# A change to a kernel

A Trainium2 kernel in raw Bass for eight cores. Each change is traced through the code before it is run; then its result is given, and at the end why.

## The inputs

From the reference program:

~~~python
D_MODEL = 1024
BATCH = 8
SEQ = 4096
DEPTH = 2
N_EVEN = (DEPTH + 1) // 2
N_ODD = DEPTH // 2
RMS_EPS = 1e-5
LN_EPS = 1e-5
D_FF = 4 * D_MODEL
GM_WIDTH = D_MODEL
GM_GROUPS = 8
GM_CH = GM_WIDTH // GM_GROUPS
GM_CHUNK = 128
SSM_D_INNER = D_MODEL
SSM_HEADDIM = 64
SSM_HEADS = SSM_D_INNER // SSM_HEADDIM
SSM_GROUPS = 4
SSM_STATE = 128
SSM_CONV = 4
SSD_CHUNK = 128
SSM_CONV_DIM = SSM_D_INNER + 2 * SSM_GROUPS * SSM_STATE
IN_EVEN = 2 * GM_WIDTH + SSM_D_INNER + SSM_CONV_DIM + SSM_HEADS
MIX_EVEN = GM_WIDTH + SSM_D_INNER
ATTN_HEADS = 16
ATTN_KV_HEADS = 2
ATTN_HEAD_DIM = 64
ATTN_WINDOW = 128
ATTN_BLOCK = ATTN_WINDOW
QKV_DIM = (ATTN_HEADS + 2 * ATTN_KV_HEADS) * ATTN_HEAD_DIM
kernel_name = "hybrid_gmlp_ssd_swa_sinks"
def setup_inputs(seed: int = 0) -> dict:
    key = jax.random.key(seed)
    ks = jax.random.split(key, 24)
    nrm = jax.random.normal
    f32 = jnp.float32
    dt0 = jnp.exp(jax.random.uniform(ks[10], (N_EVEN, SSM_HEADS), f32, np.log(1e-3), np.log(1e-1)))
    return {
        "x": nrm(ks[0], (BATCH, SEQ, D_MODEL), f32),
        "norm_mix_g": 1.0 + 0.02 * nrm(ks[1], (DEPTH, D_MODEL), f32),
        "norm_mlp_g": 1.0 + 0.02 * nrm(ks[2], (DEPTH, D_MODEL), f32),
        "final_norm_g": 1.0 + 0.02 * nrm(ks[3], (D_MODEL,), f32),
        "w_in_even": nrm(ks[4], (N_EVEN, D_MODEL, IN_EVEN), f32) * D_MODEL ** -0.5,
        "w_out_even": nrm(ks[5], (N_EVEN, MIX_EVEN, D_MODEL), f32) * MIX_EVEN ** -0.5,
        "gm_ln_g": 1.0 + 0.02 * nrm(ks[6], (N_EVEN, GM_WIDTH), f32),
        "gm_ln_b": 0.02 * nrm(ks[7], (N_EVEN, GM_WIDTH), f32),
        "gm_w_s": nrm(ks[8], (N_EVEN, GM_GROUPS, GM_CHUNK, GM_CHUNK), f32) * 0.5 * GM_CHUNK ** -0.5,
        "gm_b_s": 1.0 + 0.02 * nrm(ks[9], (N_EVEN, GM_GROUPS, GM_CHUNK), f32),
        "ssm_conv_w": nrm(ks[11], (N_EVEN, SSM_CONV, SSM_CONV_DIM), f32) * SSM_CONV ** -0.5,
        "ssm_conv_b": 0.02 * nrm(ks[12], (N_EVEN, SSM_CONV_DIM), f32),
        "ssm_dt_bias": dt0 + jnp.log(-jnp.expm1(-dt0)),
        "ssm_a_log": jnp.log(jax.random.uniform(ks[13], (N_EVEN, SSM_HEADS), f32, 1.0, 16.0)),
        "ssm_d": 1.0 + 0.1 * nrm(ks[14], (N_EVEN, SSM_HEADS), f32),
        "ssm_norm_g": 1.0 + 0.02 * nrm(ks[15], (N_EVEN, SSM_D_INNER), f32),
        "w_qkv": nrm(ks[16], (N_ODD, D_MODEL, QKV_DIM), f32) * D_MODEL ** -0.5,
        "b_qkv": 0.02 * nrm(ks[17], (N_ODD, QKV_DIM), f32),
        "w_o": nrm(ks[18], (N_ODD, ATTN_HEADS * ATTN_HEAD_DIM, D_MODEL), f32) * (ATTN_HEADS * ATTN_HEAD_DIM) ** -0.5,
        "b_o": 0.02 * nrm(ks[19], (N_ODD, D_MODEL), f32),
        "attn_sinks": 0.5 * nrm(ks[20], (N_ODD, ATTN_HEADS), f32),
        "w_up": nrm(ks[21], (DEPTH, D_MODEL, D_FF), f32) * D_MODEL ** -0.5,
        "w_down": nrm(ks[22], (DEPTH, D_FF, D_MODEL), f32) * D_FF ** -0.5,
    }
~~~

## The kernel

This version passes the check below. Parts that the changes do not touch are left out, as marked.

~~~python
import numpy as np
from contextlib import ExitStack
import concourse.bass as bass
import concourse.mybir as mybir
from concourse.bass_utils import run_bass_kernel_spmd
F32 = mybir.dt.float32
BF16 = mybir.dt.bfloat16
AF = mybir.ActivationFunctionType
ALU = mybir.AluOpType
AX = mybir.AxisListType
PP_GMIX0, PP_GMLP0, PP_GMIX1, PP_GMLP1 = 0, 8, 16, 24
PP_CONVW, PP_CONVB, PP_BQ, PP_BK, PP_NG, PP_LNG, PP_LNB = 32, 96, 112, 120, 121, 129, 137
NPP = 145
BC_GF, BC_BO, BC_BV, BC_DTB, BC_ALOG, BC_DSK, BC_SINK = 0, 1024, 2048, 2176, 2192, 2208, 2224
# ... lines 15 to 21 stand in the diff
    def __init__(self, nc, st, name, per, unit=1):
        self.sem = st.enter_context(nc.semaphore(name))
        self.per, self.unit, self.given = per, unit, 0
    def at(self, t, k=0):
        return self.sem, (t * self.per + k + 1) * self.unit
    def inc(self, t, k=0):
        assert self.given == t * self.per + k, (self.given, t, k)
        self.given += 1
        return self.sem, self.unit
# ... lines 31 to 41 left out
def plan():
    pts = []
    def add(name, side=0, first=(), last=()):
        pts.append([name, list(first), list(last), side])
    for oc in range(16):
        add("cv%d" % oc, 1 if oc >= 4 and oc not in (5, 8) else 0, [oc // 4] if oc % 4 == 0 else [], [oc // 4] if oc % 4 == 3 else [])
    for i in range(8):
        add("z%d" % i, 0, [M_Z + i // 4] if i % 4 == 0 else [], [M_Z + i // 4] if i % 4 == 3 else [])
    for i in range(8):
        add("u%d" % i, 0, [M_U + i // 4] if i % 4 == 0 else [], [M_U + i // 4] if i % 4 == 3 else [])
    for i in range(8):
        add("v%d" % i, 2 if i == 7 else 0, [M_V + i] if i < 2 else [], [M_V + i - 6] if i >= 6 else [])
    for g in range(8):
        add("gm%d" % g, 1 if g in (2, 5) else 0)
    for s in range(1, 5):
        for g in range(4):
            add("s%d%d" % (s, g), 0 if (s, g) in ((1, 0), (4, 3)) else 1)
    for tc in range(4):
        add("wo%d" % tc, 0, range(M_WOUT, M_WOUT + 4) if tc == 0 else [], range(M_WOUT, M_WOUT + 4) if tc == 3 else [])
    add("ab", 4)
    for u in range(64):
        b = mlp_unit(u)[1]
# ... lines 64 to 76 stand in the diff
        u += len(p[3])
    assert u == 64, u
    return pts
# ... lines 80 to 85 stand in the diff
SCALE_D = [4 * q + i for q in range(4) for i in range(2)]
SCALE_AT = {}
for b_ in SCALE_M:
    i_ = [i for i, p in enumerate(PTS) if b_ in p[1]][0] - 2
    SCALE_AT.setdefault(NAMES[i_] if i_ >= 0 else "start", []).append(b_)
TWICE_M = [M_WOUT, M_WOUT + 2] + [M_MLP + 4 * q + 2 + n for q in range(4) for n in range(2)] + [M_WO, M_WO + 1]
TWICE_D = [4 * q + 2 + n for q in range(4) for n in range(2)]
class Slots:
    def __init__(self, NT, nb, nw, twice):
        self.NT, self.nb, self.nw, self.twice = NT, nb, nw, twice
        self.casts, self.fills, self.keeps = [[] for _ in range(nw)], [[] for _ in range(nw)], [[] for _ in range(nw)]
        for i in range(NT * nb):
# ... lines 98 to 103 left out
    def is_kept(self, t, b):
        return t == (1 if b in self.twice else 0) and t + 1 < self.NT
    def slot(self, t, b):
        return (t * self.nb + b) % self.nw
    def cast(self, t, b):
        return self.casts[self.slot(t, b)].index((t, b))
    def fill(self, t, b):
        return self.fills[self.slot(t, b)].index((t, b))
    def keep(self, t, b):
        return self.keeps[self.slot(t, b)].index((t, b))
    def after(self, t, b):
        i = t * self.nb + b + self.nw
        return divmod(i, self.nb) if i < self.NT * self.nb else None
def norm_order(NT):
    seq = [("a", 0, c) for c in range(4)]
    for t in range(NT):
        seq += [("b", t, c) for c in range(4)] + [("c", t, c) for c in range(4)]
        if t + 1 < NT:
# ... lines 122 to 124 left out
def build(NT=8):
    nc = bass.Bass("TRN2", target_bir_lowering=False)
    st = ExitStack()
    nidx = norm_order(NT)
    slots_m = Slots(NT, NBM, NWM, TWICE_M)
    slots_d = Slots(NT, NBD, NWD, TWICE_D)
# ... lines 131 to 140 left out
    w_qkv_d = dram("w_qkv", [1024, 1280], F32, "ExternalInput")
# ... lines 142 to 148 left out
    wscr_m = dram("wscr_m", [NBM, 128, 4096], BF16, "Internal")
    wscr_d = dram("wscr_d", [NBD, 128, 4096], BF16, "Internal")
    def cut(ap2d):
        return ap2d.rearrange("(kc p) c -> p kc c", p=128)
    def mlp_blocks(l):
        out = []
        for q in range(4):
            for i in range(2):
                c = 1024 * q + 512 * i
                out.append(cut(w_up_d[l, :, c:c + 512]))
            for n in range(2):
                out.append(cut(w_down_d[l, 1024 * q:1024 * (q + 1), 512 * n:512 * (n + 1)]))
        return out
# ... lines 162 to 171 stand in the diff
    gain_m.update({b: 16 for b in (30, 31, 32)})
    h = [sb("h%d" % i, [128, 4, 1024], F32) for i in range(2)]
    yTm = sb("yTm", [128, 8, 512], BF16)
# ... lines 175 to 202 left out
    kT = sb("kT", [128, 640], BF16)
# ... lines 204 to 212 left out
    K = 1024
    SCR_BYTES = 60 * K
    scr = sb("scr", [128, SCR_BYTES // 2], BF16)
    def sview(off, shape, dt):
# ... lines 217 to 220 left out
        assert off % 4 == 0 and off + nb <= SCR_BYTES, (off, nb)
# ... lines 222 to 239 left out
    Eb = [yTm[:, 4 + 2 * i:6 + 2 * i, :].rearrange("p a b -> p (a b)").bitcast(F32) for i in range(2)]
# ... lines 241 to 243 left out
    qT = sview(0, [8, 512], BF16)
    aoT = sview(8 * K, [4, 8, 128], BF16)
# ... lines 246 to 256 left out
    def bank(b):
        return pairs[b // 2][:, (b % 2) * 512:(b % 2 + 1) * 512]
    def bank16(b):
        return pairs[b // 2][:].bitcast(BF16)[:, (b % 2) * 1024:(b % 2 + 1) * 1024]
    def ppc(c):
        return pp[:, c:c + 1]
# ... lines 263 to 285 left out
    gm_r = sig("gm_r", 1)
# ... lines 287 to 293 left out
    v_nyt = sig("v_nyt", 1)
    p_mu = [sig("p_mu%d" % i, 64) for i in range(2)]
    v_mu = [sig("v_mu0", 64), sig("v_mu1", 32)]
# ... lines 297 to 311 left out
    p_q = sig("p_q", 10)
# ... lines 313 to 316 left out
    p_wp = sig("p_wp", 8)
# ... lines 318 to 328 left out
    a_q = sig("a_q", 9)
    a_p = sig("a_p", 64)
    a_es = sig("a_es", 4)
    a_ao = sig("a_ao", 4)
# ... lines 333 to 350 left out
    v_v = sig("v_v", 1)
    v_mx = sig("v_mx", 32)
    v_nm = sig("v_nm", 32)
    v_pt = sig("v_pt", 32)
# ... lines 355 to 357 left out
    v_at = sig("v_at", 4)
    v_wp = sig("v_wp", 8)
# ... lines 360 to 366 left out
    g_bo = sig("g_bo", 4)
    def view_m(t, b):
        return ring_m[(t * NBM + b) % NWM][:, 0:8 * cols_m[b]].rearrange("p (k c) -> p k c", c=cols_m[b])
    def view_d(t, b):
        return ring_d[(t * NBD + b) % NWD][:].rearrange("p (k c) -> p k c", c=512)
    def ready_m(t, b):
        if t == 0 and b in SCALE_M:
            return m_scaled.at(SCALE_M.index(b))
        k = slots_m.slot(t, b)
        return m_cast[k].at(slots_m.cast(t, b)) if slots_m.is_cast(t, b) else m_fill[k].at(slots_m.fill(t, b))
    def ready_d(t, b):
        if t == 0 and b in SCALE_D:
            return d_scaled.at(SCALE_D.index(b))
# ... lines 380 to 385 left out
    def used_m(t, b):
        if b < M_V:
            return p_in.at(t, 4 * b + 3)
        if b < M_WOUT:
# ... lines 390 to 401 stand in the diff
    def heads(n):
        j, e = divmod(n % 8, 2)
        return n // 8, 8 * e + 2 * j, e
    def added(t, u, L):
        return v_mu[1].at(t, 8 * (u // 16) + u % 16 - 8) if L else v_mu[0].at(t, u)
    def hidden_free(t, u, L):
        q, r = divmod(u, 16)
        return a_hid[L].at(t, 8 * q + r) if r < 8 else added(t, u, L)
    def sync_program(sp):
# ... lines 411 to 418 left out
        def load_x(t, c):
            if c >= 2:
                sp.wait_ge(*v_ny.at(nidx["a", t, c - 2]))
# ... lines 422 to 431 left out
        def keep_m(t, b):
            if slots_m.is_kept(t, b):
                sp.wait_ge(*ready_m(t, b))
                k, n = slots_m.slot(t, b), 8 * cols_m[b]
# ... lines 436 to 441 left out
        def refill_m(t, b):
            nxt = slots_m.after(t, b)
            if nxt and not slots_m.is_cast(*nxt):
# ... lines 445 to 449 left out
                k, n = slots_m.slot(*nxt), 8 * cols_m[b2]
# ... lines 451 to 467 left out
        for t in range(NT):
# ... lines 469 to 490 left out
        for c in range(4):
            sp.wait_ge(*o_out[c].at(NT - 1))
    def pool_program(pool):
        pool.dma_start(out=view_m(0, 0), in_=blk_m[0]).then_inc(*m_cast[0].inc(0))
# ... lines 495 to 509 left out
        for b in range(1, NWM):
            pool.dma_start(out=view_m(0, b), in_=blk_m[b]).then_inc(*m_cast[b].inc(0))
# ... lines 512 to 521 left out
        def cast_m(t, b):
            nxt = slots_m.after(t, b)
            if nxt and slots_m.is_cast(*nxt):
# ... lines 525 to 527 left out
                pool.dma_start(out=view_m(*nxt), in_=blk_m[nxt[1]]).then_inc(*m_cast[slots_m.slot(*nxt)].inc(slots_m.cast(*nxt)))
# ... lines 529 to 535 left out
        def pt(t, name):
            for b in LAST[name]:
                cast_m(t, b)
            if t == 0 and name == "tl0":
                for b in range(NWD):
                    pool.dma_start(out=view_d(0, b), in_=blk_d[b]).then_inc(*d_cast[b].inc(0))
            if t:
                for u in SIDE[name]:
                    side(t - 1, u)
                if name == "tl4":
                    final(t - 1, 3)
# ... lines 547 to 552 left out
        def rsqrt(out, in_, n, eps):
            pool.tensor_scalar(out=in_, in0=in_, scalar1=eps, scalar2=None, op0=ALU.add).then_inc(*g_eps.inc(g_eps.given))
            pool.wait_ge(*g_eps.at(g_eps.given - 1))
            return pool.tensor_tensor(out=out, in0=in_, in1=mhalf[:, 0:n], op=ALU.pow)
        def norm_r(q, t, c):
            i = nidx[q, t, c]
            pool.wait_ge(*a_nsq.at(i))
            rsqrt(nrs[:, i % 4:i % 4 + 1], nss[:, i % 4:i % 4 + 1], 1, 1024.0 * EPS).then_inc(*g_nrs.inc(i))
# ... lines 561 to 566 left out
        for c in range(4):
            norm_r("a", 0, c)
        for t in range(NT):
            for name in NAMES:
# ... lines 571 to 574 left out
                elif name in ("wo1", "wo2", "wo3", "ab"):
                    norm_r("b", t, 3 if name == "ab" else int(name[2]) - 1)
                elif name in ("b60", "b62", "b63"):
                    norm_r("c", t, int(name[1:]) // 2 - 30 if name != "b63" else 2)
                elif name[0] == "g":
# ... lines 580 to 583 left out
                elif name[0] == "s":
# ... lines 585 to 604 left out
                elif name == "wo0":
                    groups_r(t, 3)
                elif name == "bd":
                    norm_r("c", t, 3)
                    if t == 0:
                        pool.wait_ge(*c_in[5].at(0))
                    for c in range(4):
                        pool.wait_ge(*v_ny.at(nidx["c", t, c]))
                        pool.tensor_tensor(out=h[t % 2][:, c, :], in0=h[t % 2][:, c, :], in1=bcv(BC_BO, 1024), op=ALU.add).then_inc(*g_bo.inc(t, c))
# ... lines 614 to 621 stand in the diff
                    pool.tensor_copy(out=vtok[:, 0, :], in_=vtok[:, 4, :]).then_inc(*g_kv.inc(t, 1))
                pt(t, name)
        for u in range(64):
            side(NT - 1, u)
        final(NT - 1, 3)
    def tensor_program(pe):
        pe.wait_ge(*set_pool.at(2))
        def norm_t(q, t, c, free=None):
            i = nidx[q, t, c]
            pe.wait_ge(*v_ny.at(i))
            if free:
                pe.wait_ge(*free)
            if i >= 2:
                pe.wait_ge(*v_nyt.at(i - 2))
            for j in range(8):
                m = pe.transpose(out=bank16(3 if q == "a" else 4 + i % 2)[:, j * 128:(j + 1) * 128], in_=ys[i % 2][:, j * 128:(j + 1) * 128], identity=ident_bf[:])
            m.then_inc(*p_nt.inc(i))
        def unit(t, u, L):
            q, blk, what = mlp_unit(u)
# ... lines 641 to 652 stand in the diff
            if u == mlp_first_unit(blk):
                pe.wait_ge(*ready)
            yT = yTd if L else yTm
            if u == 0:
                pe.wait_ge(*v_nyt.at(nidx["d" if L else "b", t, 3]))
# ... lines 658 to 664 left out
            m.then_inc(*p_mu[L].inc(t, u))
        def pt(t, name):
            if t:
                for u in SIDE[name]:
                    unit(t - 1, u, 1)
        for c in range(4):
            norm_t("a", 0, c, free=v_nyt.at(c - 1) if c else None)
        for t in range(NT):
            for oc in range(16):
                w = view_m(t, M_XBC + oc // 4)
                if oc % 4 == 0:
                    pe.wait_ge(*ready_m(t, M_XBC + oc // 4))
                if oc == 0:
                    pe.wait_ge(*v_nyt.at(nidx["a", t, 3]))
                if oc >= 4:
# ... lines 680 to 686 stand in the diff
                if oc == 10:
                    if t:
                        pe.wait_ge(*v_nyt.at(nidx["d", t - 1, 3]))
                    else:
                        pe.wait_ge(*set_dve.at(1))
                        pe.wait_ge(*v_nyt.at(nidx["a", 0, 3]))
                    for tc in range(4):
# ... lines 694 to 700 stand in the diff
                n, tc = divmod(i, 4)
                w = view_m(t, M_Z + n)
                if tc == 0:
                    pe.wait_ge(*ready_m(t, M_Z + n))
# ... lines 705 to 709 left out
                for k in range(8):
                    m = pe.matmul(bank(i % 4), lhsT=yTm[:, k, tc * 128:(tc + 1) * 128], rhs=w[:, k, :], start=k == 0, stop=k == 7)
# ... lines 712 to 722 left out
                elif i < 6:
# ... lines 724 to 740 left out
            for i in range(8):
                w = view_m(t, M_U + i // 4)
                if i % 4 == 0:
                    pe.wait_ge(*ready_m(t, M_U + i // 4))
                pe.wait_ge(*(a_z.at(t, 4 + i) if i < 4 else a_u.at(t, i - 4)))
                for k in range(8):
                    m = pe.matmul(bank(i % 4), lhsT=w[:, k, (i % 4) * 128:(i % 4 + 1) * 128], rhs=yTm[:, k, :], start=k == 0, stop=k == 7)
# ... lines 748 to 760 left out
            for i in range(8):
                tc, n = divmod(i, 2)
                w = view_m(t, M_V + n)
                if tc == 0:
                    pe.wait_ge(*ready_m(t, M_V + n))
                pe.wait_ge(*(a_u.at(t, 4 + i) if i < 4 else a_v.at(t, i - 4)))
                for k in range(8):
                    m = pe.matmul(bank(i % 4), lhsT=yTm[:, k, tc * 128:(tc + 1) * 128], rhs=w[:, k, :], start=k == 0, stop=k == 7)
# ... lines 769 to 845 left out
            for tc in range(4):
                for n in range(2):
                    if tc == 0:
                        for k in range(2):
                            pe.wait_ge(*ready_m(t, M_WOUT + 2 * n + k))
# ... lines 851 to 854 left out
                    elif i == 2:
                        pe.wait_ge(*v_t.at(t, 10))
                    elif i >= 3:
                        pe.wait_ge(*v_wo.at(t, i - 3))
                    pe.wait_ge(*v_mb.at(t, tc))
                    for k in range(16):
                        w = view_m(t, M_WOUT + 2 * n + k // 8)
# ... lines 862 to 866 left out
                if tc:
                    norm_t("b", t, tc - 1, free=v_pa.at(t, 3))
                pt(t, "wo%d" % tc)
            pt(t, "ab")
            norm_t("b", t, 3)
            for u in range(64):
                unit(t, u, 0)
                if u in (61, 63):
                    norm_t("c", t, (u - 61) // 2)
                pt(t, "b%d" % u)
            pt(t, "bc")
# ... lines 878 to 914 stand in the diff
                    cs = slice(tc * 128, (tc + 1) * 128)
# ... lines 916 to 923 stand in the diff
                if n >= 2:
                    i = n - 2
                    tc, hd, e = heads(i)
                    pe.wait_ge(*v_pt.at(t, i))
                    if i % 8 == 0:
                        pe.wait_ge(*(v_at.at(t, tc - 1) if tc else v_nyt.at(nidx["c", t, 3])))
                    for x in range(2):
                        for hf in range(2):
                            m = pe.matmul(pairs[2][:, (hd + x) * 64:(hd + x + 1) * 64], lhsT=PT[i % 2][:, 2 * x + hf, :], rhs=vtok[:, tc + hf, e * 64:(e + 1) * 64], start=hf == 0, stop=hf == 1)
                    m.then_inc(*p_pv.inc(t, i))
# ... lines 934 to 943 stand in the diff
                        pe.wait_ge(*v_nyt.at(nidx["a", t + 1, i // 8]))
                    for e in range(2):
                        for hf in range(2):
                            m = pe.transpose(out=bank16(2 + i % 2)[:, (2 * e + hf) * 128:(2 * e + hf + 1) * 128], in_=Pb[i % 2][:, e, hf * 128:(hf + 1) * 128], identity=ident_bf[:])
# ... lines 948 to 977 stand in the diff
            unit(NT - 1, u, 1)
    def scalar_program(act):
        act.wait_ge(*c_in[1].at(0))
        act.activation(out=aneg[:], in_=bcv(BC_ALOG, 16), func=AF.Exp).then_inc(*set_act.inc(0))
        def norm_sq(q, t, c):
            i = nidx[q, t, c]
            if q == "a":
                act.wait_ge(*(x_in[c % 2].at(t - 1, c // 2) if t else x0_in[c].at(0)))
                src = xs[c % 2] if t else h[0][:, c, :]
            else:
                act.wait_ge(*(v_wo.at(t, 2 * c + 1) if q == "b" else v_mu[0].at(t, 57 + 2 * c) if q == "c" else v_wp.at(t, 2 * c + 1)))
                src = h[t % 2][:, c, :]
            if i >= 2:
                act.wait_ge(*p_nt.at(i - 2))
            act.activation(out=ys[i % 2][:], in_=src, func=AF.Square, accum_out=nss[:, i % 4:i % 4 + 1]).then_inc(*a_nsq.inc(i))
        def unit(t, u, L):
            q, blk, what = mlp_unit(u)
            if what[0] == "up":
                bk = bank(6 + u % 2 if L else u % 4)
                if L:
                    act.wait_ge(*p_mu[1].at(t, u))
                    act.activation(out=bk, in_=bk, func=AF.Relu).then_inc(*a_rl.inc(t, 8 * q + what[1]))
                    act.wait_ge(*a_rl.at(t, 8 * q + what[1]))
                else:
                    act.wait_ge(*v_mu[0].at(t, u))
                act.activation(out=hid[:, what[1], :], in_=bk, func=AF.Square).then_inc(*a_hid[L].inc(t, 8 * q + what[1]))
            elif L and q == 3 and what[2] == 1:
                tc = what[1]
                act.wait_ge(*added(t, u, 1))
# ... lines 1007 to 1010 left out
        def pt(t, name):
            if t:
                for u in late + SIDE[name][:-1]:
                    unit(t - 1, u, 1)
                late[:] = SIDE[name][-1:]
        for c in range(4):
            norm_sq("a", 0, c)
        act.wait_ge(*set_dve.at(0))
        for t in range(NT):
            def conv_in(oc):
# ... lines 1021 to 1023 left out
                act.activation(out=acc[oc % 4], in_=bank(oc % 4), func=AF.Identity, bias=ppc(PP_CONVB + oc), scale=ppc(PP_CONVW + 48 + oc)).then_inc(*a_cv.inc(t, oc))
# ... lines 1025 to 1036 left out
            for i in range(8):
# ... lines 1038 to 1043 left out
                elif i < 6:
# ... lines 1045 to 1047 left out
            for i in range(8):
                if i == 0:
                    if t == 0:
                        act.wait_ge(*gm_r.at(7))
# ... lines 1052 to 1054 left out
                    act.activation(out=dts[:, 3, :], in_=dts[:, 2, :], func=AF.Ln, bias=1.0).then_inc(*a_dt.inc(t, 1))
# ... lines 1056 to 1069 left out
            def exps(tc, g):
# ... lines 1071 to 1076 left out
                for hh in range(4):
                    c = tc * 16 + 4 * g + hh
                    a = act.activation(out=Eb[g % 2][:, hh * 128:(hh + 1) * 128], in_=bank(1)[:, hh * 128:(hh + 1) * 128], func=AF.Exp, bias=dts[:, 10, c:c + 1])
# ... lines 1080 to 1109 left out
            for tc in range(4):
                if tc == 1:
                    normed(3)
                if tc:
                    norm_sq("b", t, tc - 1)
                pt(t, "wo%d" % tc)
            norm_sq("b", t, 3)
            pt(t, "ab")
            for u in range(64):
                unit(t, u, 0)
                if u in (59, 61, 63):
                    norm_sq("c", t, (u - 59) // 2)
                pt(t, "b%d" % u)
# ... lines 1123 to 1137 stand in the diff
                    sl = ast[:, tc % 2]
                    act.wait_ge(*v_nm.at(t, n))
                    if n >= 2:
                        act.wait_ge(*p_pt.at(t, n - 2))
                    for i in range(2):
                        act.activation(out=Pb[n % 2][:, i, :], in_=bank(n % 2)[:, i * 256:(i + 1) * 256], func=AF.Exp, bias=sl[:, 1, hd + i:hd + i + 1], scale=0.125, accum_out=sl[:, 2, hd + i:hd + i + 1]).then_inc(*a_p.inc(t, 2 * n + i))
# ... lines 1144 to 1147 left out
                if n >= 11 and n % 8 == 3:
                    tc = n // 8 - 1
                    act.wait_ge(*p_ao.at(t, tc))
# ... lines 1151 to 1163 stand in the diff
    def vector_program(dve):
        dve.wait_ge(*c_in[0].at(0))
        dve.wait_ge(*c_in[1].at(0))
# ... lines 1167 to 1175 left out
        for hd in range(16):
            dve.tensor_scalar(out=identD[:, hd, :], in0=ident_f, scalar1=bcv(BC_DSK + hd, 1), scalar2=None, op0=ALU.mult)
        def norm_y(q, t, c):
            i = nidx[q, t, c]
            src = xs[c % 2] if q == "a" and t else h[t % 2][:, c, :]
            dve.wait_ge(*g_nrs.at(i))
            dve.tensor_scalar(out=ys[i % 2][:], in0=src, scalar1=nrs[:, i % 4:i % 4 + 1], scalar2=None, op0=ALU.mult).then_inc(*v_ny.inc(i))
        def norm_e(q, t, c):
            i = nidx[q, t, c]
            dve.wait_ge(*p_nt.at(i))
            yT = yTd if q == "d" else yTm
            dve.tensor_copy(out=yT[:, :, c * 128:(c + 1) * 128], in_=bank16(3 if q == "a" else 4 + i % 2).rearrange("p (j t) -> p j t", t=128)).then_inc(*v_nyt.inc(i))
# ... lines 1188 to 1191 left out
        def scale_m(b):
            dve.wait_ge(*m_cast[b % NWM].at(b // NWM))
            scale(view_m(0, b), gain_m[b], m_scaled.inc(SCALE_M.index(b)))
        def scale_d(b):
            dve.wait_ge(*d_cast[b % NWD].at(b // NWD))
            scale(view_d(0, b), 24, d_scaled.inc(SCALE_D.index(b)))
# ... lines 1198 to 1200 left out
        def unit(t, u, L):
# ... lines 1202 to 1210 left out
            dve.wait_ge(*p_mu[L].at(t, u))
            if what[0] == "up":
                dve.tensor_scalar(out=bk, in0=bk, scalar1=0.0, scalar2=None, op0=ALU.max).then_inc(*v_mu[L].inc(t, u))
            else:
                if r == 8:
                    dve.wait_ge(*(added(t, 16 * q - 1, L) if q else v_wp.at(t, 7) if L else v_wo.at(t, 7)))
                hv = h[t % 2][:, what[1], what[2] * 512:(what[2] + 1) * 512]
                dve.tensor_tensor(out=hv, in0=bk, in1=hv, op=ALU.add).then_inc(*v_mu[L].inc(t, 8 * q + r - 8 if L else u))
# ... lines 1219 to 1221 left out
        def pt(t, name):
            if t == 0:
                for b in SCALE_AT.get(name, ()):
                    scale_m(b)
            if t == 1 and name == "cv0":
                scale_d(0)
            if t:
                for u in late + SIDE[name][:-1]:
                    unit(t - 1, u, 1)
                late[:] = SIDE[name][-1:]
                if name == "tl4":
                    final(t - 1, 3)
        for c in range(4):
            norm_y("a", 0, c)
            if c:
                norm_e("a", 0, c - 1)
        norm_e("a", 0, 3)
        pt(0, "start")
        for t in range(NT):
            for oc in range(16):
# ... lines 1242 to 1245 left out
                dve.tensor_tensor(out=a_[:, 0:3], in0=a_[:, 0:3], in1=corr[:, oc, :], op=ALU.add).then_inc(*v_cv.inc(t, 4 * oc))
                dve.tensor_copy(out=tails[:, oc, :], in_=bk[:, 509:512]).then_inc(*v_tl.inc(t, oc))
                for i in range(1, 4):
                    dve.wait_ge(*v_cv.at(t, 4 * oc + i - 1))
                    dve.scalar_tensor_tensor(out=a_[:, i:512], in0=bk[:, 0:512 - i], scalar=ppc(PP_CONVW + (3 - i) * 16 + oc), in1=a_[:, i:512], op0=ALU.mult, op1=ALU.add).then_inc(*v_cv.inc(t, 4 * oc + i))
# ... lines 1251 to 1255 left out
                if oc == 12:
                    dve.wait_ge(*p_dt.at(t))
                    dve.tensor_tensor(out=dts[:, 0, :].rearrange("p (c h) -> p c h", h=16), in0=bank(5)[:, 0:64].rearrange("p (c h) -> p c h", h=16), in1=bcv(BC_DTB, 16).unsqueeze(1).to_broadcast([128, 4, 16]), op=ALU.add).then_inc(*v_dt.inc(t, 0))
                if oc == 13:
# ... lines 1260 to 1265 stand in the diff
                def tap(k, n):
                    return pp[:, PP_CONVW + 16 * k:PP_CONVW + 16 * (k + 1)].unsqueeze(2).to_broadcast([128, 16, n])
                if i == 0:
# ... lines 1269 to 1272 left out
                if i == 1:
                    dve.wait_ge(*v_co.at(t, 1))
                    dve.tensor_tensor(out=corr[:, :, 0:2], in0=corr[:, :, 0:2], in1=corr1[:, :, 0:2], op=ALU.add).then_inc(*v_co.inc(t, 2))
                    dve.tensor_tensor(out=corr1[:, :, 2:3], in0=tails[:, :, 2:3], in1=tap(2, 1), op=ALU.mult).then_inc(*v_co.inc(t, 3))
                if i == 2:
                    dve.wait_ge(*v_co.at(t, 3))
                    dve.tensor_tensor(out=corr[:, :, 0:1], in0=corr[:, :, 0:1], in1=corr1[:, :, 2:3], op=ALU.add).then_inc(*v_co.inc(t, 4))
# ... lines 1280 to 1283 left out
                if t == 0 and i == 6:
                    dve.wait_ge(*c_in[3].at(0))
                    for g in range(8):
                        dve.wait_ge(*gm_rs.at(g | 3))
                        dve.scalar_tensor_tensor(out=gmR[:, g, :], in0=bank(6 + g // 4)[:, (g % 4) * 128:(g % 4 + 1) * 128], scalar=ppc(PP_LNB + g), in1=bs_f[:, g * 128:(g + 1) * 128], op0=ALU.mult, op1=ALU.add).then_inc(*gm_r.inc(g))
# ... lines 1289 to 1291 left out
            for i in range(8):
                if i == 0:
                    dve.wait_ge(*a_dt.at(t, 1))
                    dve.scalar_tensor_tensor(out=dts[:, 4, :], in0=dts[:, 0, :], scalar=0.0, in1=dts[:, 3, :], op0=ALU.max, op1=ALU.add).then_inc(*v_dt.inc(t, 2))
# ... lines 1296 to 1321 left out
            for i in range(8):
# ... lines 1323 to 1329 left out
                elif tc:
# ... lines 1331 to 1342 left out
            for g in range(8):
# ... lines 1344 to 1346 left out
                dve.scalar_tensor_tensor(out=acc[g % 2].rearrange("p (c t) -> p c t", t=128), in0=bank(4 + g % 2).rearrange("p (c t) -> p c t", t=128), scalar=ppc(PP_LNG + g), in1=gmR[:, g, :].unsqueeze(1).to_broadcast([128, 4, 128]), op0=ALU.mult, op1=ALU.add).then_inc(*v_gm.inc(t, g))
# ... lines 1348 to 1353 left out
            for s in range(1, 5):
                tc = s - 1
                y_ = t1[tc % 2]
                for g in range(4):
# ... lines 1358 to 1365 left out
                    if g == 2:
                        dve.wait_ge(*v_t.at(t, 3 * tc))
                        dve.wait_ge(*p_y.at(t, tc))
                        dve.tensor_tensor(out=y_, in0=pairs[1][:], in1=y_, op=ALU.add).then_inc(*v_t.inc(t, 3 * tc + 1))
                        dve.wait_ge(*v_t.at(t, 3 * tc + 1))
                        dve.tensor_tensor(out=y_, in0=y_, in1=sz[:, tc, :], op=ALU.mult).then_inc(*v_t.inc(t, 3 * tc + 2))
                    if g == 3:
                        dve.wait_ge(*p_s.at(t, tc))
                        dve.wait_ge(*g_pm.at(t, tc))
                        dve.tensor_tensor(out=prevT[:], in0=pairs[2][:], in1=prevT[:], op=ALU.add).then_inc(*v_pa.inc(t, tc))
# ... lines 1376 to 1380 left out
            for tc in range(4):
                if tc:
                    norm_y("b", t, tc - 1)
                for n in range(2):
                    dve.wait_ge(*p_wo.at(t, 2 * tc + n))
                    hv = h[t % 2][:, tc, n * 512:(n + 1) * 512]
                    dve.tensor_tensor(out=hv, in0=bank((0, 1, 3)[(2 * tc + n) % 3]), in1=hv, op=ALU.add).then_inc(*v_wo.inc(t, 2 * tc + n))
                    if tc == 1 and n == 1:
                        mixed(3)
                if tc:
                    norm_e("b", t, tc - 1)
                pt(t, "wo%d" % tc)
            norm_y("b", t, 3)
            pt(t, "ab")
            norm_e("b", t, 3)
            for u in range(64):
                unit(t, u, 0)
                if u in (60, 62):
                    norm_y("c", t, u // 2 - 30)
                if u == 62:
                    norm_e("c", t, 0)
                pt(t, "b%d" % u)
            norm_y("c", t, 2)
            norm_e("c", t, 1)
            pt(t, "bc")
            norm_y("c", t, 3)
# ... lines 1407 to 1419 stand in the diff
                    sl = ast[:, tc % 2]
                    dve.wait_ge(*p_sc.at(t, n))
                    dve.tensor_reduce(out=sl[:, 0, hd:hd + 2], in_=bank(n % 2).rearrange("p (e s) -> p e s", s=256), axis=AX.X, op=ALU.max).then_inc(*v_mx.inc(t, n))
                    dve.wait_ge(*v_mx.at(t, n))
                    dve.scalar_tensor_tensor(out=sl[:, 1, hd:hd + 2], in0=sl[:, 0, hd:hd + 2], scalar=-0.125, in1=negsink[:, hd:hd + 2], op0=ALU.mult, op1=ALU.min).then_inc(*v_nm.inc(t, n))
                if n >= 8 and n % 8 == 0:
                    tc = n // 8 - 1
                    dve.wait_ge(*v_nm.at(t, n - 1))
                    dve.tensor_tensor(out=ast[:, tc % 2, 3, :], in0=bcv(BC_SINK, 16), in1=ast[:, tc % 2, 1, :], op=ALU.add).then_inc(*v_sk.inc(t, tc))
                if 0 <= n - 1 < 32:
# ... lines 1430 to 1433 left out
                    dve.tensor_copy(out=PT[i % 2], in_=bank16(2 + i % 2)[:, 0:512].rearrange("p (a b) -> p a b", b=128)).then_inc(*v_pt.inc(t, i))
                if n >= 9 and n % 8 == 1:
# ... lines 1436 to 1438 left out
                    dve.wait_ge(*a_p.at(t, 16 * tc + 15))
                    dve.tensor_tensor(out=sl[:, 5, :], in0=sl[:, 4, :], in1=sl[:, 2, :], op=ALU.add).then_inc(*v_sm.inc(t, tc))
                    dve.wait_ge(*v_sm.at(t, tc))
                    dve.reciprocal(out=sl[:, 5, :], in_=sl[:, 5, :]).then_inc(*v_rc.inc(t, tc))
                    dve.wait_ge(*v_rc.at(t, tc))
                    dve.wait_ge(*p_pv.at(t, 8 * tc + 7))
# ... lines 1445 to 1468 stand in the diff
        for u in range(64):
            unit(NT - 1, u, 1)
        final(NT - 1, 3)
# ... lines 1472 to 1479 left out
def _host_inputs(inp):
    f = lambda k: np.ascontiguousarray(np.asarray(inp[k], dtype=np.float32))
    col = lambda v: np.ascontiguousarray(v.reshape(-1, 128).T)
    pairs = np.concatenate([np.arange(64) + 64 * hd for j in range(8) for hd in (j, j + 8)])
# ... lines 1484 to 1492 left out
    assert pp.shape == (128, NPP), pp.shape
# ... lines 1494 to 1497 left out
    assert bc.shape == (1, NBC), bc.shape
# ... lines 1499 to 1505 left out
def kernel(**inputs):
    x = np.asarray(inputs["x"], dtype=np.float32)
    shared = _host_inputs(inputs)
    nc = build(NT=8)
# ... lines 1510 to 1516 left out
~~~

## The check

Each version is built for the chip and then run in the instruction-level simulator with its race detector on. The run must end, and the outputs must be finite and agree with the reference within bounds. A version can fail by a data race, a semaphore race, a deadlock, NaN or inf, wrong values, a read of memory that it has not written, or a refusal by the build. The simulator fills memory that was never written with NaN and refuses most reads of bytes that still belong to an earlier tile.

## Change 1, to the kernel above

~~~diff
--- before.py
+++ after.py
@@ -15,7 +15,7 @@
 NBC = 2240
 EPS = 1e-5
 NEG = -1e30
-M_XBC, M_Z, M_U, M_V, M_WOUT, M_MLP, M_QKV, M_WO, NBM = 0, 4, 6, 8, 10, 14, 30, 33, 35
+M_XBC, M_Z, M_U, M_V, M_WOUT, M_MLP, M_KV, M_Q, M_WO, NBM = 0, 4, 6, 8, 10, 14, 30, 31, 33, 35
 NBD = 16
 NWM, NWD = 4, 2
 class Sig:
@@ -64,13 +64,18 @@
         add("b%d" % u, 0, [M_MLP + b] if u == mlp_first_unit(b) else [], [M_MLP + b] if u == mlp_last_unit(b) else [])
     add("bc", 2)
     add("bd", 2)
-    for i in range(8):
-        add("q%d" % i, 0, [M_QKV + i // 4] if i % 4 == 0 else [], [M_QKV + i // 4] if i % 4 == 3 else [])
-    add("kv", 0, [M_QKV + 2], [M_QKV + 2])
+    def q(i):
+        add("q%d" % i, 0, [M_Q + i // 4] if i % 4 == 0 else [], [M_Q + i // 4] if i % 4 == 3 else [])
+    add("kv", 0, [M_KV], [M_KV])
+    q(0)
+    q(1)
     for n in range(34):
-        add("at%d" % n, 1 if n < 32 and n % 4 else 0)
+        tl = n >= 13 and n % 8 in (5, 6)
+        add("at%d" % n, 0 if n < 7 or tl else 2 if n == 32 else 1, [M_WO, M_WO + 1] if n == 13 else [])
+        if n < 6:
+            q(n + 2)
     for i in range(5):
-        add("tl%d" % i, 1 if i < 4 else 0, [M_WO, M_WO + 1] if i == 0 else [], [M_WO, M_WO + 1] if i == 3 else [])
+        add("tl%d" % i, (2, 2, 0, 2, 0)[i], [], [M_WO, M_WO + 1] if i == 2 else [])
     u = 0
     for p in pts:
         p[3] = list(range(u, u + p[3]))
@@ -80,6 +85,9 @@
 PTS = plan()
 NAMES = [p[0] for p in PTS]
 SIDE = {p[0]: p[3] for p in PTS}
+NEXT_Q = SIDE["at7"][0]
+NEXT_WO = [SIDE[n][0] for n in ("at15", "at23", "at31", "tl3")]
+assert all(u % 2 == 0 for u in NEXT_WO + [NEXT_Q])
 FIRST = {p[0]: p[1] for p in PTS}
 LAST = {p[0]: p[2] for p in PTS}
 SCALE_M = sorted(list(range(0, 10)) + [11, 13] + [M_MLP + 4 * q + i for q in range(4) for i in range(2)] + [30, 31, 32])
@@ -162,10 +170,10 @@
     blk_m = [cut(w_in_d[:, c:c + 512]) for c in (3072, 3584, 4096, 4608, 2048, 2560, 0, 512, 1024, 1536)]
     blk_m += [cut(w_out_d[1024 * k:1024 * (k + 1), 512 * n:512 * (n + 1)]) for n in range(2) for k in range(2)]
     blk_m += mlp_blocks(0)
-    blk_m += [cut(w_qkv_d[:, 0:512]), cut(w_qkv_d[:, 512:1024]), cut(w_qkv_d[:, 1024:1280])]
+    blk_m += [cut(w_qkv_d[:, 1024:1280]), cut(w_qkv_d[:, 0:512]), cut(w_qkv_d[:, 512:1024])]
     blk_m += [cut(w_o_d[:, 512 * n:512 * (n + 1)]) for n in range(2)]
     blk_d = mlp_blocks(1)
-    cols_m = [512] * 32 + [256, 512, 512]
+    cols_m = [512] * 30 + [256] + [512] * 4
     gain_m = {b: 0 for b in range(10)}
     gain_m.update({11: 32, 13: 32})
     gain_m.update({M_MLP + b: 8 for b in SCALE_D})
@@ -390,12 +398,12 @@
             return p_in.at(t, 38 + b - M_V)
         if b < M_MLP:
             return p_wo.at(t, 6 + (b - M_WOUT) // 2)
-        if b < M_QKV:
+        if b < M_KV:
             return p_mu[0].at(t, mlp_last_unit(b - M_MLP))
-        if b < M_QKV + 2:
-            return p_q.at(t, 4 * (b - M_QKV) + 3)
-        if b == M_QKV + 2:
-            return p_q.at(t, 9)
+        if b == M_KV:
+            return p_q.at(t, 1)
+        if b < M_WO:
+            return p_q.at(t, 2 + 4 * (b - M_Q) + 3)
         return p_wp.at(t, 6 + b - M_WO)
     def used_d(t, b):
         return p_mu[1].at(t, mlp_last_unit(b))
@@ -614,8 +622,8 @@
                 elif name[:2] == "at" and int(name[2:]) % 8 == 4:
                     if t + 1 < NT:
                         norm_r("a", t + 1, int(name[2:]) // 8)
-                elif name[:2] == "tl" and name != "tl0":
-                    norm_r("d", t, int(name[2]) - 1)
+                elif name in ("at32", "tl0", "tl1", "tl4"):
+                    norm_r("d", t, ("at32", "tl0", "tl1", "tl4").index(name))
                 if name == "tl0":
                     pool.wait_ge(*p_pv.at(t, 31))
                     pool.tensor_copy(out=kT[:, 0:128], in_=kT[:, 512:640]).then_inc(*g_kv.inc(t, 0))
@@ -641,12 +649,14 @@
             r = u % 16
             if L:
                 w, ready, bk = view_d(t, blk), ready_d(t, blk), bank(6 + u % 2)
-                if u >= 2:
+                if t + 1 < NT and u - u % 2 == NEXT_Q:
+                    pe.wait_ge(*a_q.at(t + 1, 7 + u % 2))
+                elif t + 1 < NT and u - u % 2 in NEXT_WO:
+                    pe.wait_ge(*v_wp.at(t + 1, 2 * NEXT_WO.index(u - u % 2) + u % 2))
+                elif u >= 2:
                     pe.wait_ge(*hidden_free(t, u - 2, 1))
-                elif t:
-                    pe.wait_ge(*added(t - 1, 62 + u, 1))
-                elif u == 0:
-                    pe.wait_ge(*gm_r.at(7))
+                else:
+                    pe.wait_ge(*(added(t - 1, 62 + u, 1) if t else v_wp.at(0, 6 + u)))
             else:
                 w, ready, bk = view_m(t, M_MLP + blk), ready_m(t, M_MLP + blk), bank(u % 4)
                 pe.wait_ge(*(hidden_free(t, u - 4, 0) if u >= 4 else v_wo.at(t, 7)))
@@ -680,7 +690,7 @@
                     pe.wait_ge(*v_cv.at(t, 4 * (oc - 4) + 3))
                     pe.wait_ge(*v_tl.at(t, oc - 4))
                 elif t:
-                    pe.wait_ge(*v_wp.at(t - 1, 4 + oc))
+                    pe.wait_ge(*(a_p.at(t - 1, 61), a_p.at(t - 1, 63), v_pt.at(t - 1, 30), a_ao.at(t - 1, 3))[oc])
                 for k in range(8):
                     m = pe.matmul(bank(oc % 4), lhsT=w[:, k, (oc % 4) * 128:(oc % 4 + 1) * 128], rhs=yTm[:, k, :], start=k == 0, stop=k == 7)
                 m.then_inc(*p_in.inc(t, oc))
@@ -694,7 +704,7 @@
                         for k in range(8):
                             m = pe.matmul(bank(5)[:, tc * 16:(tc + 1) * 16], lhsT=yTm[:, k, tc * 128:(tc + 1) * 128], rhs=wdt[:, k, :], start=k == 0, stop=k == 7)
                     m.then_inc(*p_dt.inc(t))
-                if t and oc == 1:
+                if t and oc == 2:
                     norm_t("d", t - 1, 3)
                 pt(t, "cv%d" % oc)
             for i in range(8):
@@ -878,37 +888,52 @@
             norm_t("c", t, 2)
             pt(t, "bd")
             norm_t("c", t, 3)
-            for i in range(8):
-                w = view_m(t, M_QKV + i // 4)
-                if i % 4 == 0:
-                    pe.wait_ge(*ready_m(t, M_QKV + i // 4))
-                if i == 0:
-                    pe.wait_ge(*v_nyt.at(nidx["c", t, 3]))
-                pe.wait_ge(*(v_mu[0].at(t, 60 + i) if i < 4 else a_q.at(t, i - 4)))
-                for k in range(8):
-                    m = pe.matmul(bank(i % 4), lhsT=w[:, k, (i % 4) * 128:(i % 4 + 1) * 128], rhs=yTm[:, k, :], start=k == 0, stop=k == 7)
-                m.then_inc(*p_q.inc(t, i))
-                pt(t, "q%d" % i)
-            w = view_m(t, M_QKV + 2)
-            pe.wait_ge(*ready_m(t, M_QKV + 2))
-            pe.wait_ge(*a_q.at(t, 4))
+            w = view_m(t, M_KV)
+            pe.wait_ge(*ready_m(t, M_KV))
+            pe.wait_ge(*v_nyt.at(nidx["c", t, 3]))
+            pe.wait_ge(*v_mu[0].at(t, 60))
             for k in range(8):
                 m = pe.matmul(bank(0), lhsT=w[:, k, 0:128], rhs=yTm[:, k, :], start=k == 0, stop=k == 7)
-            m.then_inc(*p_q.inc(t, 8))
-            pe.wait_ge(*a_q.at(t, 5))
+            m.then_inc(*p_q.inc(t, 0))
+            pe.wait_ge(*v_mu[0].at(t, 61))
             for tc in range(4):
                 for k in range(8):
                     m = pe.matmul(bank(1)[:, tc * 128:(tc + 1) * 128], lhsT=yTm[:, k, tc * 128:(tc + 1) * 128], rhs=w[:, k, 128:256], start=k == 0, stop=k == 7)
-            m.then_inc(*p_q.inc(t, 9))
+            m.then_inc(*p_q.inc(t, 1))
             pt(t, "kv")
+            def query(i):
+                w = view_m(t, M_Q + i // 4)
+                if i % 4 == 0:
+                    pe.wait_ge(*ready_m(t, M_Q + i // 4))
+                if i >= 2:
+                    pe.wait_ge(*a_q.at(t, i - 1))
+                else:
+                    pe.wait_ge(*(hidden_free(t - 1, NEXT_Q - 2 + i, 1) if t else gm_r.at(7)))
+                for k in range(8):
+                    m = pe.matmul(bank(6 + i % 2), lhsT=w[:, k, (i % 4) * 128:(i % 4 + 1) * 128], rhs=yTm[:, k, :], start=k == 0, stop=k == 7)
+                m.then_inc(*p_q.inc(t, 2 + i))
+                pt(t, "q%d" % i)
+            def project(tc, n):
+                w = view_m(t, M_WO + n)
+                if tc == 0:
+                    pe.wait_ge(*ready_m(t, M_WO + n))
+                if n == 0:
+                    pe.wait_ge(*a_ao.at(t, tc))
+                if t:
+                    pe.wait_ge(*hidden_free(t - 1, NEXT_WO[tc] - 2 + n, 1))
+                else:
+                    pe.wait_ge(*(v_wp.at(0, 2 * (tc - 1) + n) if tc else a_q.at(0, 7 + n)))
+                for k in range(8):
+                    m = pe.matmul(bank(6 + n), lhsT=aoT[:, tc, k, :], rhs=w[:, k, :], start=k == 0, stop=k == 7)
+                m.then_inc(*p_wp.inc(t, 2 * tc + n))
             def heads_t(tc):
                 pe.wait_ge(*v_at.at(t, tc))
                 pe.wait_ge(*v_pt.at(t, 8 * tc + 9 if tc < 3 else 31))
                 for j in range(8):
                     m = pe.transpose(out=bank16(3)[:, j * 128:(j + 1) * 128], in_=attn[tc % 2][:, j * 128:(j + 1) * 128], identity=ident_bf[:])
                 m.then_inc(*p_ao.inc(t, tc))
-            pe.wait_ge(*a_q.at(t, 8))
-            pe.wait_ge(*v_v.at(t))
+            query(0)
+            query(1)
             for n in range(34):
                 if n < 32:
                     tc, hd, e = heads(n)
@@ -916,8 +941,12 @@
                     bk = bank(n % 2)
                     if n >= 2:
                         pe.wait_ge(*a_p.at(t, 2 * (n - 2) + 1))
+                    else:
+                        pe.wait_ge(*(v_v.at(t) if n else a_q.at(t, 0)))
                     mk = maskb0 if t == 0 and tc == 0 else maskb
                     pe.matmul(bk.rearrange("p (a b) -> p a b", b=256), lhsT=ident_bf[:], rhs=mk[:].unsqueeze(1).to_broadcast([128, 2, 256]), start=True, stop=False)
+                    if tc == 0:
+                        pe.wait_ge(*a_q.at(t, hd - 8 * e + 2))
                     for i in range(2):
                         m = pe.matmul(bk[:, i * 256:(i + 1) * 256], lhsT=qT[64 * e:64 * e + 64, hd - 8 * e + i, cs], rhs=kT[64 * e:64 * e + 64, tc * 128:tc * 128 + 256], start=False, stop=i == 1)
                     m.then_inc(*p_sc.inc(t, n))
@@ -934,10 +963,7 @@
                 if 0 <= n - 1 < 32:
                     i = n - 1
                     pe.wait_ge(*a_p.at(t, 2 * i + 1))
-                    if i >= 2:
-                        pe.wait_ge(*v_pt.at(t, i - 2))
-                    else:
-                        pe.wait_ge(*a_q.at(t, 6 + i))
+                    pe.wait_ge(*(v_pt.at(t, i - 2) if i >= 2 else v_mu[0].at(t, 62 + i)))
                     if i % 8 == 3 and i > 8:
                         pe.wait_ge(*a_ao.at(t, i // 8 - 1))
                     if i % 8 == 7 and t + 1 < NT:
@@ -948,30 +974,21 @@
                     m.then_inc(*p_pt.inc(t, i))
                 if n >= 11 and n % 8 == 3:
                     heads_t(n // 8 - 1)
+                if n >= 13 and n % 8 in (5, 6):
+                    project(n // 8 - 1, n % 8 - 5)
                 if n % 8 == 7 and t + 1 < NT:
                     norm_t("a", t + 1, n // 8, free=v_pt.at(t, n - 2))
                 pt(t, "at%d" % n)
+                if n < 6:
+                    query(n + 2)
             for i in range(5):
-                if i < 4:
-                    for n in range(2):
-                        if i == 0:
-                            pe.wait_ge(*ready_m(t, M_WO + n))
-                        w = view_m(t, M_WO + n)
-                        x = 2 * i + n
-                        pe.wait_ge(*a_ao.at(t, i))
-                        if x < 2:
-                            pe.wait_ge(*a_p.at(t, 2 * (30 + x) + 1))
-                        elif x < 4:
-                            pe.wait_ge(*(v_pt.at(t, 31) if x == 2 else a_ao.at(t, 3)))
-                        else:
-                            pe.wait_ge(*v_wp.at(t, x - 4))
-                        for k in range(8):
-                            m = pe.matmul(bank(x % 4), lhsT=aoT[:, i, k, :], rhs=w[:, k, :], start=k == 0, stop=k == 7)
-                        m.then_inc(*p_wp.inc(t, x))
                 if i == 0:
                     heads_t(3)
-                if i >= 2:
-                    norm_t("d", t, i - 2, free=v_at.at(t, 3))
+                if i == 2:
+                    project(3, 0)
+                    project(3, 1)
+                if 1 <= i <= 3:
+                    norm_t("d", t, i - 1, free=v_at.at(t, 3))
                 pt(t, "tl%d" % i)
         norm_t("d", NT - 1, 3)
         for u in range(64):
@@ -1123,15 +1140,17 @@
             pt(t, "bc")
             norm_sq("c", t, 3)
             pt(t, "bd")
-            for i in range(8):
-                act.wait_ge(*p_q.at(t, i))
-                act.activation(out=qT[:, i, :], in_=bank(i % 4), func=AF.Identity, bias=ppc(PP_BQ + i)).then_inc(*a_q.inc(t, i))
-                pt(t, "q%d" % i)
-            act.wait_ge(*p_q.at(t, 8))
+            act.wait_ge(*p_q.at(t, 0))
             if t:
                 act.wait_ge(*g_kv.at(t - 1, 0))
-            act.activation(out=kT[:, 128:640], in_=bank(0), func=AF.Identity, bias=ppc(PP_BK)).then_inc(*a_q.inc(t, 8))
+            act.activation(out=kT[:, 128:640], in_=bank(0), func=AF.Identity, bias=ppc(PP_BK)).then_inc(*a_q.inc(t, 0))
             pt(t, "kv")
+            def query(i):
+                act.wait_ge(*p_q.at(t, 2 + i))
+                act.activation(out=qT[:, i, :], in_=bank(6 + i % 2), func=AF.Identity, bias=ppc(PP_BQ + i)).then_inc(*a_q.inc(t, 1 + i))
+                pt(t, "q%d" % i)
+            query(0)
+            query(1)
             for n in range(34):
                 if n < 32:
                     tc, hd, _ = heads(n)
@@ -1151,13 +1170,19 @@
                     act.activation(out=aoT[:, tc, :, :], in_=bank16(3).rearrange("p (j t) -> p j t", t=128), func=AF.Copy).then_inc(*a_ao.inc(t, tc))
                 if n % 8 == 4 and t + 1 < NT:
                     norm_sq("a", t + 1, n // 8)
+                if n in (30, 33):
+                    norm_sq("d", t, n // 33)
                 pt(t, "at%d" % n)
+                if n < 6:
+                    query(n + 2)
             for i in range(5):
                 if i == 0:
                     act.wait_ge(*p_ao.at(t, 3))
                     act.activation(out=aoT[:, 3, :, :], in_=bank16(3).rearrange("p (j t) -> p j t", t=128), func=AF.Copy).then_inc(*a_ao.inc(t, 3))
-                if i:
-                    norm_sq("d", t, i - 1)
+                if i == 1:
+                    norm_sq("d", t, 2)
+                if i == 4:
+                    norm_sq("d", t, 3)
                 pt(t, "tl%d" % i)
         for u in late + list(range(64)):
             unit(NT - 1, u, 1)
@@ -1260,6 +1285,8 @@
                     dve.wait_ge(*v_dt.at(t, 0))
                     dve.scalar_tensor_tensor(out=dts[:, 1, :], in0=dts[:, 0, :], scalar=-1.0, in1=dts[:, 0, :], op0=ALU.mult, op1=ALU.max).then_inc(*v_dt.inc(t, 1))
                 if t and oc == 0:
+                    norm_y("d", t - 1, 3)
+                if t and oc == 2:
                     norm_e("d", t - 1, 3)
                 pt(t, "cv%d" % oc)
             for i in range(8):
@@ -1407,13 +1434,19 @@
             norm_e("c", t, 2)
             pt(t, "bd")
             norm_e("c", t, 3)
-            for i in range(8):
-                pt(t, "q%d" % i)
-            dve.wait_ge(*p_q.at(t, 9))
+            dve.wait_ge(*p_q.at(t, 1))
             if t:
                 dve.wait_ge(*g_kv.at(t - 1, 1))
             dve.tensor_tensor(out=vtok[:, 1:5, :], in0=bank(1).rearrange("p (c d) -> p c d", d=128), in1=bcv(BC_BV, 128).unsqueeze(1).to_broadcast([128, 4, 128]), op=ALU.add).then_inc(*v_v.inc(t))
             pt(t, "kv")
+            pt(t, "q0")
+            pt(t, "q1")
+            def project(tc, n):
+                dve.wait_ge(*p_wp.at(t, 2 * tc + n))
+                if n == 0:
+                    dve.wait_ge(*g_bo.at(t, tc))
+                hv = h[t % 2][:, tc, n * 512:(n + 1) * 512]
+                dve.tensor_tensor(out=hv, in0=bank(6 + n), in1=hv, op=ALU.add).then_inc(*v_wp.inc(t, 2 * tc + n))
             for n in range(34):
                 if n < 32:
                     tc, hd, _ = heads(n)
@@ -1445,24 +1478,30 @@
                     if tc >= 2:
                         dve.wait_ge(*p_ao.at(t, tc - 2))
                     dve.tensor_tensor(out=hs(attn[tc % 2]), in0=hs(pairs[2][:]), in1=bc16(sl[:, 5, :]), op=ALU.mult).then_inc(*v_at.inc(t, tc))
+                if n >= 14 and n % 8 in (6, 7):
+                    project(n // 8 - 1, n % 8 - 6)
                 if n % 8 == 6 and t + 1 < NT:
                     norm_y("a", t + 1, n // 8)
                 if n % 8 == 7 and t + 1 < NT:
                     norm_e("a", t + 1, n // 8)
+                if n == 33:
+                    norm_y("d", t, 0)
                 pt(t, "at%d" % n)
+                if n < 6:
+                    pt(t, "q%d" % (n + 2))
             for i in range(5):
-                if i < 4:
-                    for n in range(2):
-                        dve.wait_ge(*p_wp.at(t, 2 * i + n))
-                        if n == 0:
-                            dve.wait_ge(*g_bo.at(t, i))
-                        hv = h[t % 2][:, i, n * 512:(n + 1) * 512]
-                        dve.tensor_tensor(out=hv, in0=bank((2 * i + n) % 4), in1=hv, op=ALU.add).then_inc(*v_wp.inc(t, 2 * i + n))
-                if i >= 2:
-                    norm_e("d", t, i - 2)
-                if i:
-                    norm_y("d", t, i - 1)
+                if i == 0:
+                    norm_y("d", t, 1)
+                if i == 2:
+                    norm_y("d", t, 2)
+                if 2 <= i <= 3:
+                    project(3, i - 2)
+                if 1 <= i <= 3:
+                    if t and i == 1:
+                        dve.wait_ge(*p_mu[1].at(t - 1, 55))
+                    norm_e("d", t, i - 1)
                 pt(t, "tl%d" % i)
+        norm_y("d", NT - 1, 3)
         norm_e("d", NT - 1, 3)
         if NT == 1:
             scale_d(0)
~~~

### Trace

1. Hunks in order.
- Constants: KV becomes block 30, Q blocks 31 and 32, WO 33 and 34.
- `plan()`: `kv` goes first, the queries are spread over at0..at5, and the side counts of `at*` and `tl*` change.
- `NEXT_Q` and `NEXT_WO` are new side-unit indices.
- `blk_m` and `cols_m` are reordered. `used_m` gets new `p_q` indices.
- Pool: `norm_r("d")` moves to at32, tl0, tl1, tl4.
- PE `unit`: new waits for banks 6/7. PE cv: new waits for banks 0 to 3. `norm_t("d",3)` moves to cv2.
- PE attention: kv in banks 0/1, `query` and `project` in banks 6/7, and a new tail.
- ACT: kT first, then `query`; `norm_sq("d")` at n=30, n=33, tl1, tl4.
- DVE: `norm_y("d",3)` at cv0, `norm_e` at cv2, `project` at n%8 in (6,7) and at tl2/tl3, with d norms moved.

2. Side counts. cv gives 10, v7 2, gm 2, s 14, ab 4: 32 in all. bc and bd make 36. For at7..at33 there are 27 points, less six zero points (13, 14, 21, 22, 29, 30), with one extra at at32: 22. The tail gives 6. The total is 64, so the assert holds. The numbering is at7..12 = 36..41, at15..20 = 42..47, at23..28 = 48..53, at31 = 54, at32 = 55,56, at33 = 57, tl0 = 58,59, tl1 = 60,61, tl2 = none, tl3 = 62,63. Hence `NEXT_Q` = 36 and `NEXT_WO` = [42, 48, 54, 62], all even.

3. Weight blocks. `cols_m` has 30+1+4 = 35 entries, with 256 columns at block 30, matching `w_qkv_d[:, 1024:1280]`. `used_m`: KV gives `p_q` 1, Q0 gives 5 and Q1 gives 9, which are queries 3 and 7. Block 32 is scaled two points before q4, at q3; its cast follows block 28, long used. Gains 30, 31, 32 still name the three qkv blocks. This closes.

4. Scores. Is qT ready for each head pair? n=0 waits `a_q` 2 (queries 0 and 1). n=2 waits `a_q.at(t, 2 + 2)`, which is query 3, issued after at1. n=6 waits `a_q` 8, query 7, issued after at5. The ACT order (at1 then query 3) needs only scores 1 from PE, so no loop forms. kT is covered by `a_q` 0 at n=0, and vtok by `v_v` at n=1, before the first PV at n=2. Closed.

5. Banks 0 to 3. Bank 0 and bank 1 for k and v wait for `v_mu[0]` 60 and 61. PT transposes 0 and 1 in banks 2 and 3 wait for 62 and 63. In the next tile, cv0..cv3 wait for `a_p` 61, `a_p` 63, `v_pt` 30 and `a_ao` 3: the last readers of scores 30, scores 31, PT 30 and the head transpose. The dropped `v_wp` wait also covered PE's aoT reads. The Trainium skill's TensorE page says that matmuls start and complete in program order, so `p_in` still implies them.

6. Banks 6 and 7. Query i≥2 waits `a_q` i-1, which is query i-2. Queries 0 and 1 wait for units 34 and 35. Units 36 and 37 wait for `a_q` 7 and 8. Projections 0 to 2 follow units 40/41, 46/47 and 52/53, and units 42/43, 48/49 and 54/55 wait for the matching `v_wp`. Bank ownership is sound. Whether each of these waits can be met is a separate matter: DVE postpones its last unit of a point.

7. DVE's postponement: `for u in late + SIDE[name][:-1]: unit(t - 1, u, 1)` and then `late[:] = SIDE[name][-1:]`. For projection 0: unit 41 belongs to at12 and is postponed to the end of at13. PE needs it for `project(0,1)` at n=14. DVE's at13 needs nothing from PE's at14, so this closes. Projections 1 and 2 have the same form, with 47 flushed at at21 and 53 at at29.

8. yTd overwrite. Units of t-1 read yTd last at unit 55. DVE waits `p_mu[1].at(t - 1, 55)` before `norm_e("d",t,0)`. Closed.

9. d norms up to tl1. `norm_sq` d0 at n=30 needs `v_wp` 1 and `p_nt` of a2 (n=23). d1 at n=33 needs `v_wp` 3 and `p_nt` of a3 (n=31). Pool at at32 and tl0 follows, then DVE `norm_y` d0 at n=33 and d1 at tl0. PE tl1 transposes d0, and ACT's d2 at tl1 can proceed. No cycle so far.

10. Tail at t=1, DVE. At tl0 `late` holds 57, so DVE runs 57 and 58 and keeps 59. At tl1: `norm_e` d0, then 59 and 60, keeping 61. At tl2, in code order: `norm_y("d", t, 2)`, `project(3, 0)`, `norm_e("d", t, i - 1)` with i-1 = 1, and only then `pt(t, "tl2")`, where `SIDE["tl2"]` is empty and `late` = [61] is flushed.

11. Tail at t=1, PE. At tl1: `norm_t` d0, then units 60 (waits for 58, met) and 61 (waits for 59, met at DVE's tl1). At tl2, `project(3, 0)` waits `hidden_free(0, 60, 1)`, met at DVE's tl1. `project(3, 1)` waits `hidden_free(0, 62 - 2 + 1, 1)`. Here 61 = 16·3+13, so r=13 and the result is `added(0, 61, 1)` = `v_mu[1].at(0, 29)`, value 30. The only increment with that index is DVE's unit 61, `v_mu[L].inc(t, 8 * q + r - 8 ...)` = 29. After both projections, PE reaches `norm_t("d", 1, 1)`, which increments `p_nt` for d1.

12. Can DVE reach unit 61? Its `norm_e("d", 1, 1)` first waits `p_nt.at(nidx["d", 1, 1])`. That increment stands behind PE's `project(3, 1)`, which waits for unit 61, which stands behind this same `norm_e`. Could another engine or an earlier count release it? `p_nt` counts in index order (`Sig.inc` asserts it), and only PE increments it. `v_mu[1]` is incremented in order by DVE's unit calls alone. Neither wait has another source, so PE and DVE block each other whatever the timing.

13. Does tile 0 escape? With t=0, `project(3, 1)` waits `v_wp.at(0, 5)`, which DVE gives at n=31, and no side units exist. Tile 0 passes its tail; the cycle first closes in tile 1.

14. cv2's `norm_t` d3 needs `norm_y` d3 from DVE's cv0, which depends on PE's cv0, ACT's tl4 and cv0, and Pool's tl4: no cycle. `sync_program` and the Pool side work are partly left out, and nothing printed there can supply unit 61. No race or bad value was found earlier.

15. The ranked finding is one certain fault: at tl2 of tile 1, PE waits in `project(3, 1)` for `v_mu[1]` unit 61, while DVE waits in `norm_e("d", 1, 1)` for the `p_nt` that PE issues afterwards. The forecast is a deadlock.

Verdict before the run: it deadlocks (chance of passing: 3 in 100).

### Result

The version deadlocked.

~~~text
DeadlockException: Deadlock detected!
simulate(): machine quiescent with 5 timeline(s) still parked — deadlock:
  Core 0: PE waits for DVE, DVE waits for PE.
  Core 0: PE is stuck at I-5783 (EventSemaphore, just before kernel.py:927): v_mu1 (Sem153) is 29 and must be >= 30. DVE I-33223 (TensorTensor, kernel.py:1243) would add 1, but comes 3 instructions after I-33220, where DVE is stuck; 226 more instructions would add to it.
  Core 0: DVE is stuck at I-33220 (EventSemaphore, just before kernel.py:1212): p_nt (Sem148) is 33 and must be >= 34. PE I-5802 (Matmult, kernel.py:645) would add 1, but comes 19 instructions after I-5783, where PE is stuck; 94 more instructions would add to it.
  Core 0: ACT is stuck at I-26774 (EventSemaphore, just before kernel.py:1026): v_mu1 (Sem153) is 29 and must be >= 30. DVE I-33223 (TensorTensor, kernel.py:1243) would add 1, but comes 3 instructions after I-33220, where DVE is stuck; 226 more instructions would add to it.
  Core 0: PL is stuck at I-39390 (EventSemaphore, just before kernel.py:562): a_fs (Sem191) is 2 and must be >= 3. ACT I-26776 (Activation, kernel.py:1026) would add 1, but comes 2 instructions after I-26774, where ACT is stuck; 29 more instructions would add to it.
  Core 0: SP is stuck at I-40712 (EventSemaphore, just before kernel.py:459): p_wp (Sem175) is 15 and must be >= 16. PE I-5791 (Matmult, kernel.py:927) would add 1, but comes 8 instructions after I-5783, where PE is stuck; 48 more instructions would add to it.
~~~

## Trying a fix

Steps 10 to 12 found it. PE waits in `project(3, 1)` for `v_mu1` >= 30, unit 61; DVE waits in `norm_e("d", 1, 1)` for `p_nt` >= 34, issued by PE's later `norm_t`. That transpose needs neither projection, so PE can issue it first.

~~~diff
--- before.py
+++ after.py
@@ -985,9 +985,9 @@
                 if i == 0:
                     heads_t(3)
+                if 1 <= i <= 3:
+                    norm_t("d", t, i - 1, free=v_at.at(t, 3))
                 if i == 2:
                     project(3, 0)
                     project(3, 1)
-                if 1 <= i <= 3:
-                    norm_t("d", t, i - 1, free=v_at.at(t, 3))
                 pt(t, "tl%d" % i)
         norm_t("d", NT - 1, 3)
~~~

At tl2 the transpose of d1 needs only `norm_y` d1 from DVE's tl0 and older bank readers. `project(3, 0)` needs unit 60, already added. DVE then passes `norm_e` d1 and flushes unit 61, which frees `project(3, 1)`. ACT, Pool and SP follow. No count or buffer changes. The risk is a second fault in the left-out `final` code or in the new tile boundary, never run past tile 1; it seems small. Chance of passing: 86 in 100.

The patched version passed the check.

The pass confirms that the tail of each simulated tile completes once PE transposes d1 ahead of the projections; the patched version was not run on a chip. The patch cures the fault. It gives up only the old issue order on PE: both last projections now stand behind the transpose of d1. DVE could instead run the `pt` of tl2 before `norm_e`, untested. The forecast's risk in `final` was a guess at left-out lines.

## Why change 1 failed

The rule comes from the code: each engine's program meets its waits in order, and neither semaphore has another source. A wait on a unit that DVE keeps in `late` can be met only if nothing ahead of the flush needs what the waiting engine issues later.

Before the change, `norm_e` in the tail ran with i-2, and the projections used banks 0 to 3 and waited for no side unit. A chip would hang too (not run).

The trace in hindsight. The forecast was right. Steps 10 to 12 decided it. The message adds `p_nt` 33 against 34, a number the trace did not form. It also bears out step 13, since tile 0 got through its tail. One detail of step 7 is false: unit 53 has r=5, so `hidden_free` waits there for `a_hid`, and it is ACT's `late`, not DVE's, whose flush at at29 meets the wait. The step's conclusion stands. Step 7 rests partly on left-out DVE lines in at13, and step 9 on the left-out part of `norm_order`; the message's 34 fits the indices of step 9. Step 14's view of cv2 is borne out too: the failing run got past cv2 of tile 1, where d3 of tile 0 is transposed, and the patched version, with the same cv2 code, passed.

To carry over. When a change makes one engine wait for a unit that another engine defers by one point, find the exact point where the deferred unit is flushed, and check that no wait ahead of the flush needs something the first engine issues after its own wait. Do it for a tile with side units, since tile 0 has none.
